# A change to a kernel

A Trainium2 kernel in Tile for eight cores. Each change is traced through the code before it is run; then its result is given, and at the end why.

## The inputs

From the reference program:

~~~python
D_MODEL = 1024
BATCH = 1
SEQ = 256
DEPTH = 2
PLE_DIM = 256
EPS = 1e-6
N_ATTN_HEADS = 8
N_BUCKETS = 32
MAX_DISTANCE = 128
SC_WIDTH = D_MODEL // 2
CONV_WIDTH = 3
SWA_HEADS = N_ATTN_HEADS
SWA_KV_HEADS = 2
SWA_HEAD_DIM = (D_MODEL // 2) // SWA_HEADS
SWA_WINDOW = 128
SWA_BLOCK = 128
SWA_Q_WIDTH = SWA_HEADS * SWA_HEAD_DIM
SWA_KV_WIDTH = SWA_KV_HEADS * SWA_HEAD_DIM
D_IN_EVEN = 3 * SC_WIDTH + SWA_Q_WIDTH + 2 * SWA_KV_WIDTH
MOBA_HEADS = N_ATTN_HEADS
MOBA_HEAD_DIM = D_MODEL // MOBA_HEADS
MOBA_BLOCK = 256
MOBA_TOPK = 3
MOBA_Q_CHUNK = 32
D_FF = ((8 * D_MODEL // 3 + 127) // 128) * 128
N_EXPERTS = 8
TOP_K = 2
D_FF_EXPERT = 7 * D_MODEL // 2
N_EVEN = (DEPTH + 1) // 2
N_ODD = DEPTH // 2
kernel_name = "hybrid_conv_swa_moba_moe_trunk"
_drawn_inputs = setup_float32
def setup_float32(seed: int = 0) -> dict:
    key = jax.random.key(0)
    ks = iter(jax.random.split(key, 40))
    f32 = jnp.float32
    def dense(shape, fan_in):
        return jax.random.normal(next(ks), shape, f32) * (fan_in ** -0.5)
    def gain(shape):
        return 1.0 + 0.05 * jax.random.normal(next(ks), shape, f32)
    return {
        "x": jax.random.normal(next(ks), (BATCH, SEQ, D_MODEL), f32),
        "p": jax.random.normal(next(ks), (DEPTH, BATCH, SEQ, PLE_DIM), f32),
        "rel_bias": 0.5 * jax.random.normal(next(ks), (N_BUCKETS, N_ATTN_HEADS), f32),
        "final_norm": gain((D_MODEL,)),
        "e_norm_mix": gain((N_EVEN, D_MODEL)),
        "e_w_in": dense((N_EVEN, D_MODEL, D_IN_EVEN), D_MODEL),
        "e_conv_w": dense((N_EVEN, CONV_WIDTH, SC_WIDTH), CONV_WIDTH),
        "e_sinks": 0.5 * jax.random.normal(next(ks), (N_EVEN, SWA_HEADS), f32),
        "e_w_out": dense((N_EVEN, SC_WIDTH + SWA_Q_WIDTH, D_MODEL), SC_WIDTH + SWA_Q_WIDTH),
        "e_norm_ffn": gain((N_EVEN, D_MODEL)),
        "e_ffn_gate": dense((N_EVEN, D_MODEL, D_FF), D_MODEL),
        "e_ffn_up": dense((N_EVEN, D_MODEL, D_FF), D_MODEL),
        "e_ffn_down": dense((N_EVEN, D_FF, D_MODEL), D_FF),
        "e_norm_ple": gain((N_EVEN, D_MODEL)),
        "e_ple_gate": dense((N_EVEN, D_MODEL, D_MODEL), D_MODEL),
        "e_ple_proj": dense((N_EVEN, PLE_DIM, D_MODEL), PLE_DIM),
        "o_norm_mix": gain((N_ODD, D_MODEL)),
        "o_w_qkv": dense((N_ODD, D_MODEL, 3 * D_MODEL), D_MODEL),
        "o_w_o": dense((N_ODD, D_MODEL, D_MODEL), D_MODEL),
        "o_norm_ffn": gain((N_ODD, D_MODEL)),
        "o_router": dense((N_ODD, D_MODEL, N_EXPERTS), D_MODEL),
        "o_exp_gate": dense((N_ODD, N_EXPERTS, D_MODEL, D_FF_EXPERT), D_MODEL),
        "o_exp_up": dense((N_ODD, N_EXPERTS, D_MODEL, D_FF_EXPERT), D_MODEL),
        "o_exp_down": dense((N_ODD, N_EXPERTS, D_FF_EXPERT, D_MODEL), D_FF_EXPERT),
        "o_norm_ple": gain((N_ODD, D_MODEL)),
        "o_ple_gate": dense((N_ODD, D_MODEL, D_MODEL), D_MODEL),
        "o_ple_proj": dense((N_ODD, PLE_DIM, D_MODEL), PLE_DIM),
    }
def setup_float32(seed=0):
    import zlib
    import numpy as np
    out = dict(_drawn_inputs(seed))
    spreads = {}
    factors = {'e_sinks': 4.742, 'o_norm_ple': 66.872, 'e_norm_ple': 3.262, 'o_norm_mix': 2.96}
    for name, (base, spread) in spreads.items():
        noise = np.random.default_rng([zlib.crc32(name.encode()), seed]).standard_normal(out[name].shape)
        drawn = base * np.exp(spread * noise) if base else spread * noise
        out[name] = jnp.asarray(drawn.astype(out[name].dtype))
    for name, factor in factors.items():
        out[name] = (out[name] * factor).astype(out[name].dtype)
    return out
def setup_inputs():
    return {k: jnp.asarray(v).astype(jnp.bfloat16) for k, v in setup_float32(0).items()}
~~~

## The kernel

This version passes the check below. Parts that the changes do not touch are left out, as marked.

~~~python
import math
import numpy as np
import concourse.bass as bass
from concourse import mybir
BF = mybir.dt.bfloat16
F32 = mybir.dt.float32
FH = mybir.dt.float16
U32 = mybir.dt.uint32
I32 = mybir.dt.int32
ACTF = mybir.ActivationFunctionType
ALU = mybir.AluOpType
AX = mybir.AxisListType
C8 = ("core_a", "core_b", "hbm")
G8 = [list(range(8))]
NEG = -1.0e30
EPS = 1e-6
def input_shard_spec():
    return {
        "e_ffn_gate": (None, None, C8),
        "e_ffn_up": (None, None, C8),
        "e_ffn_down": (None, C8, None),
        "o_w_o": (None, C8, None),
        "o_exp_gate": (None, C8, None, None),
        "o_exp_up": (None, C8, None, None),
        "o_exp_down": (None, C8, None, None),
    }
def _bucket(d):
    d = np.maximum(d, 0).astype(np.int32)
    me = 16
    sc = np.log(np.maximum(d, me).astype(np.float32) / np.float32(me)) / np.float32(math.log(128 / me))
    large = np.minimum(me + (sc * np.float32(32 - me)).astype(np.int32), 31)
    return np.where(d < me, d, large)
# ... lines 33 to 36 left out
    ident = np.eye(128)
# ... lines 38 to 41 left out
    gm = ((p[:, None] % 32) == (p[None, :] % 32)).astype(np.float32) / 1024.0
# ... lines 43 to 45 left out
    for i, hi in enumerate((128, 256)):
# ... lines 47 to 50 left out
def kernel(tc, ins, outs):
    nc = tc.nc
    out = outs[0]
    CAP = 96
# ... lines 55 to 58 left out
    V, S, T, GP, SY = nc.vector, nc.scalar, nc.tensor, nc.gpsimd, nc.sync
    def allgather(dst, src, pat, **sizes):
        with tc.collective(replica_groups=G8, shared_outs=[dst], sems=1) as cc:
            (r,) = cc.sems
            inc = cc.remote_dma_broadcast_einops(dst, src, remote_sem=r, repeat=pat, sizes=sizes or None)
            cc.wait_inc(r, inc, acquire=[dst])
    def reduce_exchange(dst, src):
        with tc.collective(replica_groups=G8, shared_outs=[dst[:]], sems=1) as cc:
            (r,) = cc.sems
            inc = 0
            for g in range(2):
                inc += cc.remote_dma_broadcast_einops(dst[64 * g:64 * g + 64], src[:, 4 * g:4 * g + 4, :], remote_sem=r, rearrange="R (S p) m f -> S (m p) R f")
            cc.wait_inc(r, inc, acquire=[dst[:]])
    KB8 = 8192
    with tc.manual_schedule(engines={mybir.EngineType.SP, mybir.EngineType.Activation, mybir.EngineType.PE, mybir.EngineType.DVE}), tc.sbuf_pool(name="W", bufs=1) as wpool, tc.sbuf_pool(name="P", bufs=1) as pool, tc.psum_pool(name="PS", bufs=2) as psp:
        _n = [0]
        regions = {"M": [6 * KB8, 99008], "F": [99008, 118272], "E": [118272, 138752], "Q": [138752, 21 * KB8], "G": [0, 3 * KB8]}
        def wtile(shape, dt, off, name):
            _n[0] += 1
            return wpool.tile(shape, dt, name=name + str(_n[0]), offset=off)
        def ra(region, shape, dt=BF, name="e"):
            n = int(np.prod(shape[1:])) * (4 if dt == F32 else 2)
            n = (n + 31) // 32 * 32
            r = regions[region]
            assert r[0] + n <= r[1], (region, name, r, n)
            off = r[0]
            r[0] += n
            return wtile(shape, dt, off, name)
        def sb(shape, dt=BF, name=None, tag=None, bufs=1):
            _n[0] += 1
            nm = (name or "t") + str(_n[0])
            return pool.tile(shape, dt, name=nm, tag=tag or nm, bufs=bufs)
        def wk(name="wk"):
            return sb([128, 256], F32, name=name, tag="wk", bufs=3)
        def tiny(shape, dt=F32, name="ty"):
            return sb(shape, dt, name=name, tag="tiny%d" % (int(np.prod(shape[1:]))), bufs=8)
        def xlt(name="xl"):
            return sb([128, 256], FH, name=name, tag="xl", bufs=3)
        def xch(name, dt=FH):
            return sb([128, 8, 256], dt, name=name, tag="xch", bufs=2)
        def snd(name):
            return sb([128, 8, 256], FH, name=name, tag="snd", bufs=1)
        def hnew():
            return sb([128, 256], F32, name="h", tag="h", bufs=2)
        def psA(shape, dt=F32):
            return psp.tile(shape, dt, tag="A", bufs=4, name="psA")
        def psB(shape, dt=F32):
            return psp.tile(shape, dt, tag="B", bufs=1, name="psB")
        def psC(shape, dt=F32):
            return psp.tile(shape, dt, tag="C", bufs=2, name="psC")
        dum = sb([128, 512], name="dum")
        V.memset(dum[:], 0.0)
        dps = psp.tile([128, 512], F32, tag="D", bufs=1, name="psD")
        def warm(n, w=512):
            for _ in range(n):
                T.matmul(dps[:, 0:w], dum[:, 0:128], dum[:, 0:w], start=True, stop=True)
        wg, wu, wd = [None] * 7, [None] * 7, [None] * 7
        pack = sb([128, 768], name="pack")
        gm = sb([128, 128], F32, name="gm")
        ident, anti, upper, ones = (pack[:, i * 128:(i + 1) * 128] for i in range(4))
        iota = pack[:, 512:768]
        epsc = sb([128, 1], F32, name="epsc")
        V.memset(epsc[:], EPS)
        def rmsL(h, gain, dst):
            sq = wk()
            ss = tiny([128, 1])
            V.scalar_tensor_tensor(out=sq[:], in0=h[:], scalar=1.0, in1=h[:], op0=ALU.mult, op1=ALU.mult, accum_out=ss[:])
            ps = psC([128, 1])
            warm(3)
            T.matmul(ps[:], gm[:], ss[:], start=True, stop=True)
            warm(3)
            hg = wk()
            V.tensor_tensor(out=hg[:, 0:160], in0=h[:, 0:160], in1=gain[:, 0:160], op=ALU.mult)
            V.tensor_tensor(out=hg[:, 160:256], in0=h[:, 160:256], in1=gain[:, 160:256], op=ALU.mult)
            rs = tiny([128, 1])
            S.activation(out=rs[:], in_=ps[:], func=ACTF.Ln, bias=epsc[:])
            S.activation(out=rs[:], in_=rs[:], func=ACTF.Exp, scale=-0.5)
            S.activation(out=dst[:, 160:256], in_=hg[:, 160:256], func=ACTF.Copy, scale=rs[:])
            return V.tensor_scalar(out=dst[:, 0:160], in0=hg[:, 0:160], scalar1=rs[:], scalar2=None, op0=ALU.mult)
        def after(n):
            for _ in range(n):
                i = V.memset(one1[:, 0:1], 1.0)
            return i
        def transL(xn, dst, vec_only=False):
            for s in range(2):
                ps = psC([128, 128], FH)
                T.transpose(ps[:], xn[:, s * 128:(s + 1) * 128], id16[:])
                i = (S.copy if s == 0 and not vec_only else V.tensor_copy)(out=dst[:, s * 128:(s + 1) * 128], in_=ps[:])
            return i
        def sumL(recv, h_old, loads=0):
            ps = psA([128, 256])
            for r in range(8):
                i = T.matmul(ps[:], ident, recv[:, r, :], start=(r == 0), stop=(r == 7))
                if r == 0 and loads:
                    issue(loads, i)
            h = hnew()
            i = V.tensor_tensor(out=h[:], in0=ps[:], in1=h_old[:], op=ALU.add)
            return h, i
        def agview(ag):
            return ag[:].rearrange("p r (s j t u) -> p s j t r u", s=2, j=4, t=2)
        def send_partial(lhs_list, rhs_list, send):
            sv = send[:].rearrange("p (j t) f -> p t j f", t=2)
            n = len(lhs_list)
            regs = [(t, hf, psA([128, 512])) for hf in range(2) for t in (1, 0)]
            for i in range(n - 1):
                for t, hf, ps in regs:
                    T.matmul(ps[:], lhs_list[i](t), rhs_list[i][:, hf * 512:(hf + 1) * 512], start=(i == 0), stop=False)
            for t, hf, ps in regs:
                T.matmul(ps[:], lhs_list[n - 1](t), rhs_list[n - 1][:, hf * 512:(hf + 1) * 512], start=(n == 1), stop=True)
                eng = V.tensor_copy if t == 1 else S.copy
                i_ = eng(out=sv[:, t, 2 * hf:2 * hf + 2, :], in_=ps[:].rearrange("p (j f) -> p j f", j=2))
            return i_
        def att_bias(H, ncol):
            L = []
            for t in (1, 0):
                lo = 128 if t == 0 else 0
                w, nk = ncol - lo, 256 - lo
                ps = psA([128, 260])
                T.matmul(ps[:, 0:w], anti, H[:, lo:ncol], start=True, stop=False)
                L.append((t, w, nk, ps))
            return L
        def att_logits(L, qT, kT):
            for t, w, nk, ps in L:
                T.matmul(ps[:, 0:nk], qT[:, t * 128:(t + 1) * 128], kT[:, 0:nk], start=False, stop=True)
            return L
        def attention(L, vtok, opart, hd, dst, mid=None, late=None):
            PT = sb([128, 3, 128], FH, name="PT", tag="PT")
# ... lines 186 to 188 left out
            for t, w, nk, ps in L:
                nm = tiny([128, 1])
                V.tensor_reduce(out=nm[:], in_=ps[:, 0:w], axis=AX.X, op=ALU.max, negate=True)
                nms.append(nm)
            for (t, w, nk, ps), nm in zip(L, nms):
                pe = sb([128, 260], FH, name="pe", tag="pe", bufs=2)
                sm = tiny([128, 1])
                S.activation(out=pe[:, 0:w], in_=ps[:, 0:w], func=ACTF.Exp, bias=nm[:], accum_out=sm[:])
                pes.append((pe, sm))
            m = mid() if mid is not None else None
            warm(3)
            for (t, w, nk, ps), (pe, sm) in zip(L, pes):
                rc = tiny([128, 1])
                V.reciprocal(rc[:], sm[:])
                pb = sb([128, 256], FH, name="pb", tag="pb", bufs=2)
                V.tensor_scalar(out=pb[:, 0:nk], in0=pe[:, 0:nk], scalar1=rc[:], scalar2=None, op0=ALU.mult)
                for b in range(nk // 128):
                    T.transpose(pst[:, t + b, :], pb[:, b * 128:(b + 1) * 128], id16[:])
                if t == 1:
                    S.copy(out=PT[:, 1:3, :], in_=pst[:, 1:3, :])
                else:
                    V.tensor_copy(out=PT[:, 0, :], in_=pst[:, 0, :])
            if late is not None:
                late(m)
            po = psA([128, 256])
            sl = slice(opart, opart + hd)
            T.matmul(po[sl, 128:256], vtok[:, 0, :], PT[:, 1, :], start=True, stop=False)
            T.matmul(po[sl, 128:256], vtok[:, 1, :], PT[:, 2, :], start=False, stop=True)
            V.tensor_copy(out=dst[sl, 128:256], in_=po[sl, 128:256])
            T.matmul(po[sl, 0:128], vtok[:, 0, :], PT[:, 0, :], start=True, stop=True)
            S.copy(out=dst[sl, 0:128], in_=po[sl, 0:128])
        def ple(xnT, wgt, pple, h):
            ps = psA([128, 256])
            for j in range(4):
                for jj in range(4):
                    for s in range(2):
                        k = 2 * jj + s
                        T.matmul(ps[32 * j:32 * j + 32, :], xnT[:, s * 128 + jj * 32:s * 128 + jj * 32 + 32], wgt[:, k, j * 256:(j + 1) * 256],
                                 start=(k == 0), stop=(k == 7), tile_position=(0, 32 * j))
            th = wk()
            S.activation(out=th[:], in_=ps[:], func=ACTF.Tanh, scale=0.5)
            S.preload_act_table_set("natural_log_exp_and_others")
            g1 = wk()
            V.scalar_tensor_tensor(out=g1[:], in0=th[:], scalar=1.0, in1=pple[:], op0=ALU.add, op1=ALU.mult)
            h2 = hnew()
            i = V.tensor_tensor(out=h2[:], in0=g1[:], in1=h[:], op=ALU.add)
            return h2, i
        def gate(dma, on):
            if on is not None:
                tc.add_manual_dep(dma.ins, on.ins.name, mybir.DependencyInfo(mybir.DependencyClass.Sync, mybir.DependencyReason.DATA), reason="pace")
        def gainL(name, reg=None, late=False):
            g = ra(reg, [128, 256], name="gain") if reg else sb([128, 256], name="gain")
            src = (ins[name] if name == "final_norm" else ins[name][0])
            base = src[0:1]
            (SY if late else GP).dma_start(out=g[:], in_=bass.AP(tensor=base.tensor, offset=base.offset, ap=[[256, 4], [0, 32], [1, 256]]))
            return g
        def pple_load(i, pown, gpid):
            psrc = ins["p"][i, 0].rearrange("(t r u) f -> r t u f", t=2, r=8)
            GP.dma_start(out=pown[:], in_=psrc[bass.ds(gpid, 1)].squeeze(0))
        def pple_of(pown, wproj):
            ps = psC([128, 2, 32], BF)
            for k in range(2):
                T.transpose(ps[:, k, :], pown[:, k * 128:(k + 1) * 128], ident[0:32, 0:32])
            pT = sb([128, 2, 32], name="pT", tag="pT")
            V.tensor_copy(pT[:], ps[:])
            pp = psA([128, 256])
            for j in range(4):
                for k in range(2):
                    T.matmul(pp[32 * j:32 * j + 32, :], pT[:, k, :], wproj[:, k, j * 256:(j + 1) * 256], start=(k == 0), stop=(k == 1), tile_position=(0, 32 * j))
            r = sb([128, 256], F32, name="pple")
            S.activation(out=r[:], in_=pp[:], func=ACTF.Copy, scale=0.5)
            return r
        queue = []
        def issue(n, on=None):
            for _ in range(min(n, len(queue))):
                gate(queue.pop(0)(), on)
                on = None
        def qdma(out_, in_):
            queue.append(lambda: SY.dma_start(out=out_, in_=in_))
        def qchunk(lst, c, unit, kind):
            def mk(hf):
                def go():
                    if lst[c] is None:
                        lst[c] = wtile([128, 8, 512], BF, unit * KB8, "w" + kind)
                    if kind == "d":
                        i0 = c * 8 + 4 * hf
                        h_, b0 = i0 // 28, i0 % 28
                        src = ins["o_exp_down"][0, 0].rearrange("(b p) d -> p b d", p=128)[:, b0:b0 + 4, h_ * 512:h_ * 512 + 512]
                        return SY.dma_start(out=lst[c][:, 4 * hf:4 * hf + 4, :], in_=src)
                    nm = "o_exp_gate" if kind == "g" else "o_exp_up"
                    src = ins[nm][0, 0].rearrange("(k p) f -> p k f", p=128)[:, 4 * hf:4 * hf + 4, c * 512:(c + 1) * 512]
                    return SY.dma_start(out=lst[c][:, 4 * hf:4 * hf + 4, :], in_=src)
                return go
            queue.extend([mk(0), mk(1)])
        send = snd("send")
        if True:
            x = ra("M", [128, 2, 1024], name="x")
            xr = ins["x"][0].rearrange("(t p) d -> p t d", p=128)
            S.dma_start(out=x[:, 0, :], in_=xr[:, 0, :])
            SY.dma_start(out=x[:, 1, :], in_=xr[:, 1, :])
            S.dma_start(out=pack[:, 0:256], in_=pack_d[:, 0:256])
            gm1 = ra("M", [1, 1024], name="gm1")
            S.dma_start(out=gm1[:], in_=ins["e_norm_mix"][0:1, :])
            oh = ra("M", [33, 768], name="oh")
            S.dma_start(out=oh[:], in_=oh_d[:, :])
            S.preload_act_table_set("natural_log_exp_and_others")
            pid = SY.partition_id()
            gpid = GP.partition_id()
            rb = ra("M", [33, 2], name="rb")
            V.memset(rb[:], NEG)
            SY.dma_start(out=rb[0:32, 0:1], in_=ins["rel_bias"][:, bass.ds(pid, 1)])
            gsb = ra("M", [1, 768], name="gsb")
            one1 = sb([1, 128], name="one1")
            V.memset(one1[:], 1.0)
            id16 = sb([128, 128], FH, name="id16")
            V.tensor_copy(id16[:], ident)
            warm(8)
            gps = []
            for hh in range(2):
                gp_ = psA([128, 512])
                T.matmul(gp_[:], one1[:], gm1[:, hh * 512:(hh + 1) * 512], start=True, stop=True)
                gps.append(gp_)
            pgs = []
            for i in range(2):
                pg = psC([1, 384])
                T.matmul(pg[:], rb[:, 0:1], oh[:, i * 384:(i + 1) * 384], start=True, stop=True)
                pgs.append(pg)
            wz = ra("M", [128, 8, 6, 64], name="wz")
            win = ins["e_w_in"][0].rearrange("(k p) c -> p k c", p=128)
            kvo = (pid // 4) * 64
            for i, o in ((1, 1536 + pid * 64), (0, pid * 64), (3, 2048 + kvo), (2, 512 + pid * 64), (5, 2176 + kvo), (4, 1024 + pid * 64)):
                SY.dma_start(out=wz[:, :, i, :], in_=win[:, :, bass.ds(o, 64)])
            GP.dma_start(out=gm[:], in_=gm_d[:, :])
            GP.dma_start(out=pack[:, 256:768], in_=pack_d[:, 256:768])
            Hs = ra("M", [128, 257], name="Hs")
            Hm = ra("Q", [128, 256], name="Hm")
            SY.dma_start(out=Hs[:, 256:257], in_=ins["e_sinks"][0:1, bass.ds(pid, 1)].broadcast_to([128, 1]))
            cw = ra("M", [64, 3], name="cw")
            SY.dma_start(out=cw[:], in_=ins["e_conv_w"][0, :, bass.ds(pid * 64, 64)].rearrange("w c -> c w"))
            cwf = ra("M", [64, 3], F32, name="cwf")
            dcw = ra("M", [64, 3, 64], name="dcw")
            x0 = ra("M", [128, 256], name="x0")
            xsrc = ins["x"][0].rearrange("(t r u) (j f) -> r j t u f", t=2, r=8, j=4)
            for j in range(4):
                GP.dma_start(out=x0[32 * j:32 * j + 32, :], in_=xsrc[bass.ds(gpid, 1), j].squeeze(0))
            g_ffn0 = gainL("e_norm_ffn", reg="Q")
            g_ple0 = gainL("e_norm_ple", reg="Q")
            pown0 = sb([32, 256], name="pown")
            pown1 = sb([32, 256], name="pown")
            pple_load(0, pown0, gpid)
            pple_load(1, pown1, gpid)
            g_mix1 = gainL("o_norm_mix", reg="Q")
            g_ffn1 = gainL("o_norm_ffn")
            wr = sb([128, 8, 8], name="wr")
            GP.dma_start(out=wr[:], in_=ins["o_router"][0].rearrange("(k p) e -> p k e", p=128))
            wout = ra("M", [128, 1024], name="wout")
            for hf in range(2):
                SY.dma_start(out=wout[64 * hf:64 * hf + 64, :], in_=ins["e_w_out"][0, bass.ds(pid * 64 + 512 * hf, 64), :])
            wfg = ra("F", [128, 8, 352], name="wfg")
            wfu = ra("F", [128, 8, 352], name="wfu")
            SY.dma_start(out=wfg[:], in_=ins["e_ffn_gate"][0].rearrange("(k p) c -> p k c", p=128))
            wfd = ra("F", [128, 3, 1024], name="wfd")
            qdma(wfd[:, 0:2, :], ins["e_ffn_down"][0, 0:256, :].rearrange("(b p) d -> p b d", p=128))
            qdma(wfd[0:96, 2, :], ins["e_ffn_down"][0, 256:352, :])
            wpg = ra("E", [128, 8, 1024], name="wpg")
            wpp = ra("E", [128, 2, 1024], name="wpp")
            qdma(wpp[:], ins["e_ple_proj"][0].rearrange("(k p) c -> p k c", p=128))
            for i in range(4):
                qdma(wpg[:, 2 * i:2 * i + 2, :], ins["e_ple_gate"][0].rearrange("(k p) c -> p k c", p=128)[:, 2 * i:2 * i + 2, :])
            wqkv = ra("Q", [128, 8, 3, 128], name="wqkv")
            qsrc = ins["o_w_qkv"][0].rearrange("(k p) c -> p k c", p=128)
            for i in range(3):
                qdma(wqkv[:, :, i, :], qsrc[:, :, bass.ds(i * 1024 + pid * 128, 128)])
            wo = ra("Q", [128, 1024], name="wo")
            qdma(wo[:], ins["o_w_o"][0])
            for c in range(7):
                qchunk(wg, c, 2 * c, "g")
                qchunk(wu, c, 2 * c + 1, "u")
            for c in range(7):
                qchunk(wd, c, 14 + c, "d")
            xT = ra("M", [128, 8, 256], FH, name="xT")
            xn = ra("M", [128, 2, 1024], FH, name="xn")
            rss = []
# ... lines 372 to 423 left out
            def conv():
                V.tensor_tensor(out=cu[:], in0=zu[0:64, :], in1=cs[:], op=ALU.mult)
                V.tensor_copy(out=vt[:], in_=zv[:])
                yc = psA([64, 256])
                for i in range(3):
                    d = i
                    T.matmul(yc[:, d:256], dcw[:, 2 - i, :], cu[:, 0:256 - d], start=(i == 0), stop=(i == 2))
                return yc
            def conv_out(yc):
                V.tensor_tensor(out=mixT[0:64, :], in0=yc[:], in1=bs[:], op=ALU.mult)
# ... lines 434 to 440 left out
            xl = xlt()
            rmsL(h, g_ffn0, xl)
            xlT = xlt()
            ti = transL(xl, xlT)
            issue(8, after(7))
            warm(7)
            ag = xch("ag")
            allgather(ag[:], xlT[:], "R p c -> S p R c")
            av = agview(ag)
            act = ra("F", [128, 3, 256], FH, name="act")
            S.preload_act_table_set("silu_and_others")
            for b in range(3):
                m = 128 if b < 2 else 96
                ps = (psA if b < 2 else psB)([128, 2, 256])
                for g, w in ((0, wfg), (1, wfu)):
                    for k in range(8):
                        T.matmul(ps[0:m, g, :], w[:, k, b * 128:b * 128 + m], av[:, k % 2, k // 2], start=(k == 0), stop=(k == 7))
                th = wk()
                S.activation(out=th[0:m], in_=ps[0:m, 0, :], func=ACTF.Silu)
                ai = V.tensor_tensor(out=act[0:m, b, :], in0=th[0:m], in1=ps[0:m, 1, :], op=ALU.mult)
            S.preload_act_table_set("natural_log_exp_and_others")
            mk = lambda b, m: (lambda t: act[0:m, b, t * 128:(t + 1) * 128])
            send2 = snd("send2")
            si = send_partial([mk(0, 128), mk(1, 128), mk(2, 96)], [wfd[:, 0, :], wfd[:, 1, :], wfd[0:96, 2, :]], send2)
            issue(1, si)
            warm(7)
            recv2 = xch("recv2")
            reduce_exchange(recv2, send2)
            pple0 = pple_of(pown0, wpp)
            h, hi = sumL(recv2, h, 5)
            xl = xlt()
            rmsL(h, g_ple0, xl)
            S.preload_act_table_set("silu_and_others")
            xlT = xlt()
            transL(xl, xlT, vec_only=True)
            h, hi = ple(xlT, wpg, pple0, h)
            xl = xlt()
            rmsL(h, g_mix1, xl)
            xlT = xlt()
            ti = transL(xl, xlT)
            issue(6, after(7))
            Lg = att_bias(Hm, 256)
            warm(6)
            ag2 = xch("ag2")
            allgather(ag2[:], xlT[:], "R p c -> S p R c")
            av = agview(ag2)
            pq = psA([128, 256])
            pk = psA([128, 256])
            pv = psC([128, 256])
            qT = ra("Q", [128, 256], FH, name="qT")
            kT = ra("Q", [128, 256], FH, name="kT")
            vt = ra("Q", [128, 2, 128], FH, name="vt")
            vT = ra("Q", [128, 256], FH, name="vT")
            for pz, i in ((pq, 0), (pk, 1), (pv, 2)):
                for k in range(8):
                    T.matmul(pz[:], wqkv[:, k, i, :], av[:, k % 2, k // 2], start=(k == 0), stop=(k == 7))
                if i == 0:
                    S.activation(out=qT[:], in_=pq[:], func=ACTF.Copy, scale=128 ** -0.5)
                elif i == 1:
                    V.tensor_copy(out=kT[:], in_=pk[:])
                else:
                    S.copy(out=vT[:], in_=pv[:])
            att_logits(Lg, qT, kT)
            pvt = psB([128, 2, 128], FH)
            def vtrans():
                for t in range(2):
                    T.transpose(pvt[:, t, :], vT[:, t * 128:(t + 1) * 128], id16[:])
                V.tensor_copy(out=vt[:], in_=pvt[:])
# ... lines 509 to 517 left out
        if True:
# ... lines 519 to 523 left out
            with tc.collective(replica_groups=G8, shared_outs=[xa[:], gc[:]], sems=2) as cc:
                inc0 = cc.remote_dma_broadcast_einops(xa[:], xl[:], remote_sem=cc.sems[0], repeat="R (m p) f -> S (R p) m f", sizes={"p": 16})
                xlT = xlt()
                transL(xl, xlT)
                pl_ = psC([32, 8])
                for k in range(8):
                    o = (k % 2) * 128 + (k // 2) * 32
                    T.matmul(pl_[:], xlT[:, o:o + 32], wr[:, k, :], start=(k == 0), stop=(k == 7))
                    top = sb([32, 8], F32, name="top")
                V.max(out=top[:], in_=pl_[:])
                e21 = sb([32, 1], F32, name="e21")
                S.activation(out=e21[:], in_=top[:, 0:1], func=ACTF.Exp, scale=-1.0, bias=top[:, 1:2])
                idx = sb([32, 8], U32, name="idx")
                V.max_index(out=idx[:], in_max=top[:], in_values=pl_[:])
                idf = sb([32, 2], F32, name="idf")
                V.tensor_scalar(out=idf[:], in0=idx[:, 0:2], scalar1=1.0, scalar2=None, op0=ALU.add)
                den = sb([32, 1], F32, name="den")
                V.tensor_scalar(out=den[:], in0=e21[:], scalar1=1.0, scalar2=None, op0=ALU.add)
                ga = sb([32, 8], F32, name="ga")
                V.tensor_scalar(out=ga[:], in0=iota[0:32, 0:8], scalar1=idf[:, 0:1], scalar2=None, op0=ALU.is_equal)
                gb = sb([32, 8], F32, name="gb")
                V.tensor_scalar(out=gb[:], in0=iota[0:32, 0:8], scalar1=idf[:, 1:2], scalar2=e21[:], op0=ALU.is_equal, op1=ALU.mult)
                gw = sb([32, 1], F32, name="gw")
                V.reciprocal(gw[:], den[:])
                gab = sb([32, 8], F32, name="gab")
                V.tensor_tensor(out=gab[:], in0=ga[:], in1=gb[:], op=ALU.add)
                gt = sb([32, 8], F32, name="gt")
                gti = V.tensor_scalar(out=gt[:], in0=gab[:], scalar1=gw[:], scalar2=None, op0=ALU.mult)
                warm(11)
                issue(100, gti)
                g_ple1 = gainL("o_norm_ple", late=True)
                g_fin = gainL("final_norm", late=True)
                inc1 = cc.remote_dma_broadcast_einops(gc[:], gt[:], remote_sem=cc.sems[1], rearrange="R (t p) S -> S (R p) t", sizes={"t": 2})
                cc.wait_inc(cc.sems[0], inc0, acquire=[xa[:]])
                cc.wait_inc(cc.sems[1], inc1, acquire=[gc[:]])
            S.preload_act_table_set("silu_and_others")
            maskb = sb([128, 2], name="maskb")
            V.tensor_scalar(out=maskb[:], in0=gc[:], scalar1=0.0, scalar2=None, op0=ALU.is_gt)
            pp = psC([128, 2])
            T.matmul(pp[:], upper, maskb[:], start=True, stop=False)
            T.matmul(pp[:, 1:2], ones, maskb[:, 0:1], start=False, stop=True)
            pcnt = psC([128, 1])
            for t in range(2):
                T.matmul(pcnt[:], ones, maskb[:, t:t + 1], start=(t == 0), stop=(t == 1))
            mask = sb([128, 2], F32, name="mask")
            V.tensor_copy(mask[:], maskb[:])
            pos = sb([128, 2], F32, name="pos")
            V.tensor_copy(pos[:], pp[:])
            warm(3)
            xe2 = sb([128, 8, 64], FH, name="xe2")
            sel = sb([128, 2, CAP], FH, name="sel")
            selg = sb([128, 2, CAP], FH, name="selg")
            for t in range(2):
                V.tensor_scalar(out=sel[:, t, :], in0=iota[:, 0:CAP], scalar1=pos[:, t:t + 1], scalar2=mask[:, t:t + 1], op0=ALU.is_equal, op1=ALU.mult)
            xe = sb([128, 8, CAP], FH, name="xe")
            for kk in range(2):
                ps = psA([128, 4, CAP])
                for k4 in range(4):
                    k = kk * 4 + k4
# ... lines 583 to 589 left out
            def scatter_sel():
                for t in range(2):
                    V.tensor_scalar(out=selg[:, t, :], in0=iota[:, 0:CAP], scalar1=pos[:, t:t + 1], scalar2=gc[:, t:t + 1], op0=ALU.is_equal, op1=ALU.mult)
                pst = psC([128, 2, 128], FH)
                for t in range(2):
                    T.transpose(pst[0:CAP, t, :], selg[:, t, :], id16[:])
                V.tensor_copy(sgT[0:CAP], pst[0:CAP])
# ... lines 597 to 621 left out
            def y_turn(g, yps):
                (V.tensor_copy if g else S.copy)(out=yT[:, 4 * g:4 * g + 4, :], in_=yps[:])
            def y_trans(g):
                pty = psC([128, 4, 128], FH)
                for m in range(4):
                    T.transpose(pty[0:CAP, m, :], yT[:, g * 4 + m, :], id16[:])
                pf = pty[0:CAP].rearrange("p m f -> p (m f)")
                o = g * 512
                V.tensor_copy(out=ysb[0:CAP, o:o + 256], in_=pf[:, 0:256])
                S.copy(out=ysb[0:CAP, o + 256:o + 512], in_=pf[:, 256:512])
            def y_scatter(g):
                o = g * 512
                for t in (1, 0):
                    ps = psA([128, 512])
                    T.matmul(ps[:], sgT[0:CAP, t, :], ysb[0:CAP, o:o + 512], start=True, stop=True)
                    i_ = (V.tensor_copy if t == 1 else S.copy)(out=sv4[:, t, 2 * g:2 * g + 2, :], in_=ps[:].rearrange("p (j f) -> p j f", j=2))
                return i_
            with tc.collective(replica_groups=G8, shared_outs=[recv4[:], ovs[:]], sems=2) as cc:
                inc = 0
                incf = cc.remote_dma_broadcast_einops(ovs[:], ovf[:], remote_sem=cc.sems[1], repeat="R p f -> S p (R f)")
                for g in range(2):
                    yps = psA([128, 4, CAP])
                    for b in range(28):
                        if g == 1 and b == 3:
                            y_trans(0)
                        if g == 1 and b == 7:
                            y_scatter(0)
                            inc += cc.remote_dma_broadcast_einops(recv4[0:64], send4[:, 0:4, :], remote_sem=cc.sems[0], rearrange="R (S p) m f -> S (m p) R f")
                        i = g * 28 + b
                        for m in range(4):
                            T.matmul(yps[:, m, :], wd[i // 8][:, i % 8, m * 128:(m + 1) * 128], actm[:, b, :], start=(b == 0 and m == 0), stop=(b == 27 and m == 3))
                    y_turn(g, yps)
                y_trans(1)
                warm(1)
                si = y_scatter(1)
                S.preload_act_table_set("natural_log_exp_and_others")
                issue(10, si)
                inc += cc.remote_dma_broadcast_einops(recv4[64:128], send4[:, 4:8, :], remote_sem=cc.sems[0], rearrange="R (S p) m f -> S (m p) R f")
                cc.wait_inc(cc.sems[0], inc, acquire=[recv4[:]])
                cc.wait_inc(cc.sems[1], incf, acquire=[ovs[:]])
            warm(7)
            pple1 = pple_of(pown1, wpp)
            hm, hi = sumL(recv4, h)
            fin = sb([128, 28 * CAP], BF, name="fin", tag="actm")
            fin = fin[:, 0:2048].rearrange("p (m f) -> p m f", m=8)
            def finish(wpg):
                xl = xlt()
                rmsL(hm, g_ple1, xl)
                S.preload_act_table_set("silu_and_others")
                xlT = xlt()
                transL(xl, xlT, vec_only=True)
                h, hi = ple(xlT, wpg, pple1, hm)
                xl = sb([128, 256], BF, name="xfin", tag="xl", bufs=3)
                rmsL(h, g_fin, xl)
                with tc.collective(replica_groups=G8, shared_outs=[fin], sems=2) as cc:
                    for g in range(2):
                        inc = cc.remote_dma_broadcast_einops(fin[:, 4 * g:4 * g + 4, :], xl[64 * g:64 * g + 64, :], remote_sem=cc.sems[g], repeat="R (m p) f -> S (R p) m f", sizes={"p": 16})
                    for g in range(2):
                        cc.wait_inc(cc.sems[g], inc, acquire=[fin[:, 4 * g:4 * g + 4, :]])
            def spill():
                lost = [None, None, None]
                for i, (nm, c) in enumerate((("o_exp_gate", 0), ("o_exp_up", 0), ("o_exp_gate", 1))):
                    lost[i] = wtile([128, 8, 512], BF, i * KB8, "wl")
                    SY.dma_start(out=lost[i][:], in_=ins[nm][0, 0].rearrange("(k p) f -> p k f", p=128)[:, :, c * 512:(c + 1) * 512])
                lg, lu = [lost[0], lost[2]] + wg[2:], [lost[1]] + wu[1:]
                V.memset(send4[:], 0.0)
                cuts = [(CAP, 64), (CAP + 64, 64), (CAP + 128, 128 - CAP)]
                xs = [xe[:, :, 0:64], xe2[:], xe[:, :, 64:192 - CAP]]
                px = [tiny([128, 2]) for _ in cuts]
                for (o, n), x_, p_ in zip(cuts, xs, px):
                    V.tensor_scalar(out=p_[:], in0=pos[:], scalar1=float(-o), scalar2=None, op0=ALU.add)
                    for t in range(2):
                        V.tensor_scalar(out=sel[:, t, 0:n], in0=iota[:, 0:n], scalar1=p_[:, t:t + 1], scalar2=mask[:, t:t + 1], op0=ALU.is_equal, op1=ALU.mult)
                    for k in range(8):
                        ps = psA([128, 64])
                        for t in range(2):
                            T.matmul(ps[:, 0:n], xa[:, (k // 2) * 2 + t, (k % 2) * 128:(k % 2) * 128 + 128], sel[:, t, 0:n], start=(t == 0), stop=(t == 1))
                        V.tensor_copy(x_[:, k, :], ps[:, 0:n])
                act2 = xch("act2")
                for (o, n), x_, p_ in zip(cuts, xs, px):
# ... lines 702 to 708 left out
                    for f in range(28):
                        pgu = psA([128, 2, 64])
                        for g, w in ((0, lg), (1, lu)):
                            for k in range(8):
                                T.matmul(pgu[:, g, 0:n], w[f // 4][:, k, (f % 4) * 128:(f % 4) * 128 + 128], x_[:, k, :], start=(k == 0), stop=(k == 7))
                        thx = sb([128, 64], F32, name="thx", tag="wk", bufs=3)
                        S.activation(out=thx[:, 0:n], in_=pgu[:, 0, 0:n], func=ACTF.Silu)
                        V.tensor_tensor(out=ax[:, f, :], in0=thx[:, 0:n], in1=pgu[:, 1, 0:n], op=ALU.mult)
                    for g in range(2):
                        ps = psA([128, 512])
                        for b in range(28):
                            i = g * 28 + b
                            T.matmul(ps[0:n, :], ax[:, b, :], wd[i // 8][:, i % 8, :], start=(b == 0), stop=(b == 27))
                        yx = sb([128, 512], FH, name="yx", tag="wk", bufs=3)
                        V.tensor_copy(yx[0:n, :], ps[0:n, :])
                        for t in range(2):
                            ps2 = psA([128, 512])
                            T.matmul(ps2[:], sgx[0:n, t, :], yx[0:n, :], start=True, stop=True)
                            d = sv4[:, t, 2 * g:2 * g + 2, :]
                            V.tensor_tensor(out=d, in0=ps2[:].rearrange("p (j f) -> p j f", j=2), in1=d, op=ALU.add)
                recv5 = xch("recv5")
                reduce_exchange(recv5, send4)
                ps = psA([128, 256])
                for r in range(8):
                    T.matmul(ps[:], ident, recv5[:, r, :], start=(r == 0), stop=(r == 7))
                V.tensor_tensor(out=hm[:], in0=ps[:], in1=hm[:], op=ALU.add)
                wpg2 = wtile([128, 8, 1024], BF, KB8, "wpg")
                SY.dma_start(out=wpg2[:], in_=ins["o_ple_gate"][0].rearrange("(k p) c -> p k c", p=128))
                finish(wpg2)
            finish(wpg)
            flag = sb([1, 1], I32, name="flag")
            V.tensor_reduce(out=flag[:], in_=ovs[:], axis=AX.X, op=ALU.max)
            over = nc.values_load(flag[0:1, 0:1], min_val=0, max_val=1)
            with tc.If(over > 0):
                spill()
            ov = out[0].rearrange("(t p) (j f) -> p j t f", t=2, j=4)
            for g in range(2):
                for t in range(2):
                    SY.dma_start(out=ov[:, 2 * g:2 * g + 2, t, :], in_=fin[:, 4 * g:4 * g + 4, :].rearrange("p (j t) f -> p j t f", t=2)[:, :, t, :])
~~~

## The check

Each version is built for the chip and then run in the instruction-level simulator with its race detector on. The run must end, and the outputs must be finite and agree with the reference within bounds. A version can fail by a data race, a semaphore race, a deadlock, NaN or inf, wrong values, a read of memory that it has not written, or a refusal by the build. The simulator fills memory that was never written with NaN and refuses most reads of bytes that still belong to an earlier tile. Tile gives a tile its slot at its first write; tiles of one tag take their slots in the order in which the code first writes them, while other ready work may be reordered; a deadlock over slots is found when the kernel is built.

## Change 1, to the kernel above

~~~diff
--- before.py
+++ after.py
@@ -106,12 +106,13 @@
             return psp.tile(shape, dt, tag="B", bufs=1, name="psB")
         def psC(shape, dt=F32):
             return psp.tile(shape, dt, tag="C", bufs=2, name="psC")
-        dum = sb([128, 512], name="dum")
+        dum = sb([128, 128], name="dum")
         V.memset(dum[:], 0.0)
         dps = psp.tile([128, 512], F32, tag="D", bufs=1, name="psD")
+        d0 = dum[:, 0:1]
         def warm(n, w=512):
             for _ in range(n):
-                T.matmul(dps[:, 0:w], dum[:, 0:128], dum[:, 0:w], start=True, stop=True)
+                T.matmul(dps[:, 0:w], dum[:], bass.AP(tensor=d0.tensor, offset=d0.offset, ap=[list(d0.ap[0]), [0, w // 128], [1, 128]]), start=True, stop=True)
         wg, wu, wd = [None] * 7, [None] * 7, [None] * 7
         pack = sb([128, 768], name="pack")
         gm = sb([128, 128], F32, name="gm")
@@ -119,6 +120,8 @@
         iota = pack[:, 512:768]
         epsc = sb([128, 1], F32, name="epsc")
         V.memset(epsc[:], EPS)
+        onec = sb([128, 1], F32, name="onec")
+        V.memset(onec[:], 1.0)
         def rmsL(h, gain, dst):
             sq = wk()
             ss = tiny([128, 1])
@@ -217,19 +220,54 @@
             V.tensor_copy(out=dst[sl, 128:256], in_=po[sl, 128:256])
             T.matmul(po[sl, 0:128], vtok[:, 0, :], PT[:, 0, :], start=True, stop=True)
             S.copy(out=dst[sl, 0:128], in_=po[sl, 0:128])
-        def ple(xnT, wgt, pple, h):
+        def rs_of(h):
+            sq = wk()
+            ss = tiny([128, 1])
+            V.scalar_tensor_tensor(out=sq[:], in0=h[:], scalar=1.0, in1=h[:], op0=ALU.mult, op1=ALU.mult, accum_out=ss[:])
+            ps = psC([128, 1])
+            T.matmul(ps[:], gm[:], ss[:], start=True, stop=True)
+            rs = tiny([128, 1])
+            S.activation(out=rs[:], in_=ps[:], func=ACTF.Ln, bias=epsc[:])
+            S.activation(out=rs[:], in_=rs[:], func=ACTF.Exp, scale=-0.5)
+            return rs
+        def hT_start(h, stop=False):
+            L = []
+            for s in range(2):
+                ps = psA([128, 128])
+                T.matmul(ps[:], h[:, s * 128:(s + 1) * 128], id32[:], start=True, stop=stop)
+                L.append(ps)
+            return L
+        def hT_add(L, recv):
+            for s in range(2):
+                for r in range(8):
+                    T.matmul(L[s][:], recv[:, r, s * 128:(s + 1) * 128], id16[:], start=False, stop=(r == 7))
+        def hT_gain(L, n, dst):
+            for s in range(2):
+                b = gT[:, 8 * n + s:8 * n + s + 1]
+                gv = bass.AP(tensor=b.tensor, offset=b.offset, ap=[list(b.ap[0]), [2, 4], [0, 32]])
+                V.tensor_tensor(out=dst[:, s * 128:(s + 1) * 128].rearrange("p (j u) -> p j u", j=4), in0=L[s][:].rearrange("p (j u) -> p j u", j=4), in1=gv, op=ALU.mult)
+        def ple(L, n, wgt, pple, h, recv=None):
+            if recv is not None:
+                hT_add(L, recv)
+            rs = rs_of(h)
+            xT = sb([128, 256], BF, name="xlb", tag="xl", bufs=3)
+            hT_gain(L, n, xT)
             ps = psA([128, 256])
             for j in range(4):
-                for jj in range(4):
-                    for s in range(2):
+                for s in range(2):
+                    for jj in range(4):
                         k = 2 * jj + s
-                        T.matmul(ps[32 * j:32 * j + 32, :], xnT[:, s * 128 + jj * 32:s * 128 + jj * 32 + 32], wgt[:, k, j * 256:(j + 1) * 256],
-                                 start=(k == 0), stop=(k == 7), tile_position=(0, 32 * j))
-            th = wk()
-            S.activation(out=th[:], in_=ps[:], func=ACTF.Tanh, scale=0.5)
-            S.preload_act_table_set("natural_log_exp_and_others")
+                        T.matmul(ps[32 * j:32 * j + 32, :], xT[:, s * 128 + jj * 32:s * 128 + jj * 32 + 32], wgt[:, k, j * 256:(j + 1) * 256],
+                                 start=(s == 0 and jj == 0), stop=(s == 1 and jj == 3), tile_position=(0, 32 * j))
+            ex = wk()
+            S.activation(out=ex[:], in_=ps[:], func=ACTF.Exp, scale=rs[:])
+            den = wk()
+            V.tensor_scalar(out=den[:, 128:256], in0=ex[:, 128:256], scalar1=1.0, scalar2=None, op0=ALU.add)
+            S.activation(out=den[:, 0:128], in_=ex[:, 0:128], func=ACTF.Ln, bias=onec[:])
             g1 = wk()
-            V.scalar_tensor_tensor(out=g1[:], in0=th[:], scalar=1.0, in1=pple[:], op0=ALU.add, op1=ALU.mult)
+            V.reciprocal(g1[:, 128:256], den[:, 128:256])
+            S.activation(out=g1[:, 0:128], in_=den[:, 0:128], func=ACTF.Exp, scale=-1.0)
+            V.tensor_tensor(out=g1[:], in0=pple[:], in1=g1[:], op=ALU.mult)
             h2 = hnew()
             i = V.tensor_tensor(out=h2[:], in0=g1[:], in1=h[:], op=ALU.add)
             return h2, i
@@ -256,7 +294,7 @@
                 for k in range(2):
                     T.matmul(pp[32 * j:32 * j + 32, :], pT[:, k, :], wproj[:, k, j * 256:(j + 1) * 256], start=(k == 0), stop=(k == 1), tile_position=(0, 32 * j))
             r = sb([128, 256], F32, name="pple")
-            S.activation(out=r[:], in_=pp[:], func=ACTF.Copy, scale=0.5)
+            S.activation(out=r[:], in_=pp[:], func=ACTF.Copy)
             return r
         queue = []
         def issue(n, on=None):
@@ -302,6 +340,7 @@
             V.memset(one1[:], 1.0)
             id16 = sb([128, 128], FH, name="id16")
             V.tensor_copy(id16[:], ident)
+            id32 = sb([128, 128], F32, name="id32")
             warm(8)
             gps = []
             for hh in range(2):
@@ -332,13 +371,16 @@
             for j in range(4):
                 GP.dma_start(out=x0[32 * j:32 * j + 32, :], in_=xsrc[bass.ds(gpid, 1), j].squeeze(0))
             g_ffn0 = gainL("e_norm_ffn", reg="Q")
-            g_ple0 = gainL("e_norm_ple", reg="Q")
             pown0 = sb([32, 256], name="pown")
             pown1 = sb([32, 256], name="pown")
             pple_load(0, pown0, gpid)
             pple_load(1, pown1, gpid)
             g_mix1 = gainL("o_norm_mix", reg="Q")
             g_ffn1 = gainL("o_norm_ffn")
+            g24 = ra("Q", [24, 128], name="g24")
+            for i, nm in enumerate(("e_norm_ple", "o_norm_ple", "o_norm_ffn")):
+                GP.dma_start(out=g24[8 * i:8 * i + 8, :], in_=ins[nm][0].rearrange("(c p) -> c p", p=128))
+            gT = sb([128, 24], F32, name="gT")
             wr = sb([128, 8, 8], name="wr")
             GP.dma_start(out=wr[:], in_=ins["o_router"][0].rearrange("(k p) e -> p k e", p=128))
             wout = ra("M", [128, 1024], name="wout")
@@ -466,14 +508,15 @@
             warm(7)
             recv2 = xch("recv2")
             reduce_exchange(recv2, send2)
+            V.tensor_copy(id32[:], ident)
+            gps_ = psC([128, 24], BF)
+            T.transpose(gps_[:], g24[:], ident[0:24, 0:24])
+            V.tensor_scalar(out=gT[:, 0:16], in0=gps_[:, 0:16], scalar1=-1.0, scalar2=None, op0=ALU.mult)
+            V.tensor_copy(gT[:, 16:24], gps_[:, 16:24])
             pple0 = pple_of(pown0, wpp)
+            hL = hT_start(h)
             h, hi = sumL(recv2, h, 5)
-            xl = xlt()
-            rmsL(h, g_ple0, xl)
-            S.preload_act_table_set("silu_and_others")
-            xlT = xlt()
-            transL(xl, xlT, vec_only=True)
-            h, hi = ple(xlT, wpg, pple0, h)
+            h, hi = ple(hL, 0, wpg, pple0, h, recv2)
             xl = xlt()
             rmsL(h, g_mix1, xl)
             xlT = xlt()
@@ -551,7 +594,6 @@
                 gti = V.tensor_scalar(out=gt[:], in0=gab[:], scalar1=gw[:], scalar2=None, op0=ALU.mult)
                 warm(11)
                 issue(100, gti)
-                g_ple1 = gainL("o_norm_ple", late=True)
                 g_fin = gainL("final_norm", late=True)
                 inc1 = cc.remote_dma_broadcast_einops(gc[:], gt[:], remote_sem=cc.sems[1], rearrange="R (t p) S -> S (R p) t", sizes={"t": 2})
                 cc.wait_inc(cc.sems[0], inc0, acquire=[xa[:]])
@@ -661,16 +703,12 @@
                 cc.wait_inc(cc.sems[1], incf, acquire=[ovs[:]])
             warm(7)
             pple1 = pple_of(pown1, wpp)
+            hL = hT_start(h)
             hm, hi = sumL(recv4, h)
             fin = sb([128, 28 * CAP], BF, name="fin", tag="actm")
             fin = fin[:, 0:2048].rearrange("p (m f) -> p m f", m=8)
-            def finish(wpg):
-                xl = xlt()
-                rmsL(hm, g_ple1, xl)
-                S.preload_act_table_set("silu_and_others")
-                xlT = xlt()
-                transL(xl, xlT, vec_only=True)
-                h, hi = ple(xlT, wpg, pple1, hm)
+            def finish(L, wpg, recv=None):
+                h, hi = ple(L, 1, wpg, pple1, hm, recv)
                 xl = sb([128, 256], BF, name="xfin", tag="xl", bufs=3)
                 rmsL(h, g_fin, xl)
                 with tc.collective(replica_groups=G8, shared_outs=[fin], sems=2) as cc:
@@ -734,8 +772,8 @@
                 V.tensor_tensor(out=hm[:], in0=ps[:], in1=hm[:], op=ALU.add)
                 wpg2 = wtile([128, 8, 1024], BF, KB8, "wpg")
                 SY.dma_start(out=wpg2[:], in_=ins["o_ple_gate"][0].rearrange("(k p) c -> p k c", p=128))
-                finish(wpg2)
-            finish(wpg)
+                finish(hT_start(hm, True), wpg2)
+            finish(hL, wpg, recv4)
             flag = sb([1, 1], I32, name="flag")
             V.tensor_reduce(out=flag[:], in_=ovs[:], axis=AX.X, op=ALU.max)
             over = nc.values_load(flag[0:1, 0:1], min_val=0, max_val=1)
~~~

### Trace

1. The diff, hunk by hunk.
 - `dum` becomes [128,128]; `warm` streams a step-0 view of it. PSUM tag D is unchanged.
 - `onec`, a [128,1] F32 column of ones, is added.
 - New `rs_of`, `hT_start`, `hT_add`, `hT_gain`, and a rewritten `ple`: tags A, C, wk, tiny and xl. Tanh is replaced by Exp, Ln and reciprocal.
 - `pple_of` loses its scale of 0.5.
 - `id32` is allocated.
 - `g_ple0` goes; `g24` (region Q) and `gT` come.
 - After `reduce_exchange(recv2, send2)`: `id32` and `gT` are built, `hT_start(h)` runs, and the old norm and transpose go.
 - `g_ple1` goes.
 - `finish(L, wpg, recv)` replaces the old form, at both calls.

2. `warm`: with w=512 the moving view is `[0, 4], [1, 128]`, or 512 elements per partition, all inside the 128 that the memset wrote. The output is 512 fp32, one bank. Does the different rank of output and operand matter? The FFN matmul already pairs a flat 256-column output with the `av[:, k % 2, k // 2]` view of shape t, r, u, so counts decide. Closed.

3. Who writes the new constants? `onec` is memset at the top. `id32` is first written by `V.tensor_copy(id32[:], ident)`, which stands before `hT_start(h)`. `g24` gets three DMAs into rows 0:8, 8:16 and 16:24, which covers [24,128]. `T.transpose(gps_[:], g24[:], ident[0:24, 0:24])` gives [128,24] in BF, matching its source. The two Vector copies write `gT` columns 0:16 (negated) and 16:24. Every column is written before `hT_gain` reads it.

4. Is `g24` overwritten early? It lies in region Q, where the late `wd` chunks also land. Those chunks stand in the queue behind 11 earlier items and 28 gate/up halves, and their tiles are first created when popped. The transpose is traced before `sumL(recv2, h, 5)` pops its five. Region Q gives up 512 bytes for `g_ple0` and takes 256. In the pool `dum` frees 768 and `g_ple1` 512, against 512 for `id32` and small columns. Space shrinks.

5. Layout of the transposed h. h holds token u and quarter j at partition 32j+u, with 256 features along the row. The matmul `h[:, s*128:(s+1)*128]` against `id32` gives row p, column 32j+u, for feature 256j+128s+p. Its gain row is c = 2j+s. `gv` starts at 8n+s with step 2 over j: for n=0, s=1 it visits 1, 3, 5, 7; for n=1, s=0 it visits 8, 10, 12, 14. Both are right. In `ple` the slice `s*128 + jj*32` pairs with `k = 2*jj + s`, and the flags sit on the first (s=0, jj=0) and last (s=1, jj=3) matmul.

6. PSUM groups. L0 and L1 stay open with `stop=False` while `sumL` runs on PE. Could a `start` clear their bits? PSUM tiles are padded to a bank, so each group has its own bank. Order in tag A: pp, L0, L1, the sum, then ple's `ps` as fifth tile. That one needs the slot of pp, which the `pple` activation has already read. `hT_add` adds r=0..7 and ends at `stop=(r == 7)`, before `hT_gain` reads. fp32 operands open the group and fp16 ones continue it; the accumulator is fp32 throughout. In spill, `hT_start(hm, True)` closes at once and `recv` is None, so the sum already in `hm` is not added twice.

7. Slots elsewhere. wk, three bufs: sq, ex, den, g1; g1 takes the slot of sq, whose only write is over. h, two bufs: `h2` takes the old h, whose last readers `hT_start` and `sumL` precede it on PE and DVE. xl: `xlb` is 512 bytes, as the others. recv2 and recv4 gain a PE reader ahead of any reuse. The removed `transL` waits guarded only tiles that no longer exist. Is there a cycle? Each producer stands before its consumer on the printed in-order streams; none appears.

8. Algebra. The old form was 0.5·pp·(1+tanh(z/2)) = pp·sigmoid(z). The new one is pp/(1+exp(−z)); the minus sign comes from `gT[:, 0:16]` with scalar −1.0, and the normalizer from `scale=rs[:]`. `gm` sums partitions equal modulo 32, so rs at 32j+u belongs to token u, which is the token of `ps` at that partition. The formula agrees.

9. Range of the new exponent. `S.activation(out=ex[:], in_=ps[:], func=ACTF.Exp, scale=rs[:])` has no bound or max subtraction. How large is −z? For n=0, `e_norm_ple` carries the factor 3.262 and the gate weights have spread 1/32 over 1024 inputs, so z has a spread near 3.3; even five spreads are about 16, harmless.
 For n=1, `o_norm_ple` carries 66.872. Normalized h has unit mean square, so z has a spread near 67. fp32 exp passes its maximum at about 88.7, which is 1.33 spreads. About 9 per cent of the values have −z above that: of 32·1024 per core, roughly three thousand.

10. What do those elements become? exp(150) or exp(250) has no finite fp32 value, so `ex` holds +inf. On the vector half, `den` = inf + 1 = inf and its reciprocal is 0. On the scalar half, Ln of inf is expected to be inf, and Exp with scale −1.0 gives 0; the Trainium skill's page "ScalarE: Activation LUTs" gives −Inf→0 and +Inf→+Inf for exp. So the limit would be a correct gate of 0, and the product with `pple` stays finite. The output may thus recover, yet infinity is written to `ex` and `den` on the way. The replaced Tanh saturated at ±1 and never left range. This happens in `finish(hL, wpg, recv4)`, on every core and every schedule.

11. Rounding: hT is now BF before the gate, with a relative step near 2^-9, so z moves by about a tenth at spread 67. Most gates are saturated there, so this is a lesser risk than step 9. Lines left out in spill and attention settle nothing here.

12. Weighing. Slots, groups, layout and first writes hold up. The one certain event is overflow of the unclamped exp under `o_norm_ple`'s gain of about 67; infinities on the way are the forecast failure. The remaining doubt is whether an infinity that collapses to zero downstream is let through.

Verdict before the run: it produces NaN or inf (chance of passing: 15 in 100).

### Result

The version produced NaN or inf.

~~~text
concourse.bass_interp.WorkerFailure: Worker process crashed during simulation: 1 (exit code 1), 2 (exit code 1), 3 (exit code 1), 4 (exit code 1), 5 (exit code 1), 6 (exit code 1), 7 (exit code 1), 8 (exit code 1)
Worker 1 raised bass_rust.NonfiniteError: dt.float32@psA_1883_set:[[256, 128], [1, 256]]_acted has 3023 nonfinite elements, 9.2254638671875%
(The other workers' errors are in this exception's `raised`, and on stderr.)
~~~

## Trying a fix

Step 9 found it: 3023 nonfinite float32 elements, 9.225 per cent of `psA_1883`'s 128·256, match its estimate for the Exp under `o_norm_ple`. The other workers' errors are not printed. The exponent needs an upper bound before Exp; the shared `ple` serves both layers and `spill`.

~~~diff
--- before.py
+++ after.py
@@ -261,5 +261,6 @@
                                  start=(s == 0 and jj == 0), stop=(s == 1 and jj == 3), tile_position=(0, 32 * j))
             ex = wk()
-            S.activation(out=ex[:], in_=ps[:], func=ACTF.Exp, scale=rs[:])
+            V.tensor_scalar(out=ex[:], in0=ps[:], scalar1=rs[:], scalar2=30.0, op0=ALU.mult, op1=ALU.min)
+            S.activation(out=ex[:], in_=ex[:], func=ACTF.Exp)
             den = wk()
             V.tensor_scalar(out=den[:, 128:256], in0=ex[:, 128:256], scalar1=1.0, scalar2=None, op0=ALU.add)
~~~

Capping the scaled exponent at 30 keeps `ex` and `den` near 1e13 at most, and both reciprocal paths finite; the gate there is about 1e-13 instead of nearer zero, which is negligible. `ex` is reused in place, so the count of wk tiles stays. New risks are one Vector instruction that mixes a pointer and an immediate scalar, and the BF rounding of `xT`, whose effect on the gates near a spread of 67 the overflow had hidden. Neither looks likely to fail. Chance of passing: 82 in 100.

The patched version passed the check.

The run confirms that the infinity is gone, that a pointer and an immediate scalar may share the instruction, and that the BF `xT` stays within bounds; the patched version was not run on a chip. The patch cures the fault. It gives up the scale folded into Exp and puts one Vector instruction between the gate matmuls and Exp. The one cap in `ple` also serves the `spill` call, so no other printed place needs it.

## Why change 1 failed

The check stops at a nonfinite activation result, even where pp/(1+exp(−z)) has a finite limit; that rule comes from the message. Before the change `ACTF.Tanh` kept the gate bounded.

On a chip only the checker's objection is likely to be missing: an infinite denominator is expected to give the correct gate of 0, though Ln and reciprocal of infinity were not tried there.

The trace in hindsight. Step 9 decided it, and all eight workers failed, as step 10 expected of every core.

Steps 4 and 7 hold on a recount: 11 queue items before 28 gate and up halves, 768 bytes freed by `dum`, 512 by `g_ple1`, four `wk` tiles over three bufs.

Step 10's "Ln of inf is expected to be inf" and its reciprocal of 0 were expectations and stay unsettled. Step 12's open doubt, whether an infinity that later collapses would be let through, is settled: the checker stops at the activation. Step 11's rounding worry is eased, since the patched version keeps the BF tile and passes. No second fault showed.

To carry over. When a bounded activation such as Tanh is replaced by a bare Exp, compute the spread of its argument from the input factors, gain included, and compare the largest values expected, several spreads out, with about 88.7, because an infinity on the way fails this check even where the final gate has a finite limit.
